# A change to a kernel

A Trainium2 kernel in Tile. Each change is traced through the code before it is run; then its result is given, and at the end why.

## The inputs

From the reference program:

~~~python
D_MODEL = 1024
BATCH = 1
SEQ = 256
DEPTH = 2
CHUNK = 64
HEAD_DIM = 64
N_HEADS = D_MODEL // HEAD_DIM
DECAY_LORA = 64
AAA_LORA = 64
GATE_LORA = 128
GN_EPS = 64e-5
RMS_EPS = 1e-6
Q_BLOCK = 128
D_FF = 3584
N_EXPERTS = 8
TOP_K = 2
MOE_ROW_BLOCK = 256
N_A = (DEPTH + 1) // 2
N_B = DEPTH // 2
kernel_name = 'hybrid_rwkv7_fox_moe_trunk'
_drawn_inputs = setup_inputs
def setup_inputs(seed: int = 0) -> dict:
    key = jax.random.key(seed)
    ks = iter(jax.random.split(key, 40))
    f32 = jnp.float32
    D, H, N, F, E = D_MODEL, N_HEADS, HEAD_DIM, D_FF, N_EXPERTS
    nrm = lambda shape, s: jax.random.normal(next(ks), shape, f32) * s
    uni = lambda shape, lo, hi: jax.random.uniform(next(ks), shape, f32, lo, hi)
    return {
        'x': nrm((BATCH, SEQ, D), 1.0),
        'norm_g': 1.0 + nrm((DEPTH, 2, D), 0.02),
        'final_g': 1.0 + nrm((D,), 0.02),
        'rwkv_mu': uni((N_A, 6, D), 0.0, 1.0),
        'rwkv_w_rkv': nrm((N_A, 3, D, D), D ** -0.5),
        'rwkv_w0': uni((N_A, D), -5.0, 1.0),
        'rwkv_w1': nrm((N_A, D, DECAY_LORA), D ** -0.5),
        'rwkv_w2': nrm((N_A, DECAY_LORA, D), 0.5 * DECAY_LORA ** -0.5),
        'rwkv_a0': nrm((N_A, D), 0.1),
        'rwkv_a1': nrm((N_A, D, AAA_LORA), D ** -0.5),
        'rwkv_a2': nrm((N_A, AAA_LORA, D), 0.5 * AAA_LORA ** -0.5),
        'rwkv_g1': nrm((N_A, D, GATE_LORA), D ** -0.5),
        'rwkv_g2': nrm((N_A, GATE_LORA, D), GATE_LORA ** -0.5),
        'rwkv_k_k': 0.85 + nrm((N_A, D), 0.02),
        'rwkv_k_a': 1.0 + nrm((N_A, D), 0.02),
        'rwkv_r_k': nrm((N_A, H, N), 0.1),
        'rwkv_gn_g': 1.0 + nrm((N_A, D), 0.02),
        'rwkv_gn_b': nrm((N_A, D), 0.02),
        'rwkv_w_o': nrm((N_A, D, D), D ** -0.5),
        'fox_w_in': nrm((N_B, D, 4 * D + H), D ** -0.5),
        'fox_b_f': uni((N_B, H), 1.0, 4.0),
        'fox_q_gain': 1.0 + nrm((N_B, N), 0.02),
        'fox_k_gain': 1.0 + nrm((N_B, N), 0.02),
        'fox_w_o': nrm((N_B, D, D), D ** -0.5),
        'ffn_w_gu': nrm((N_A, D, 2 * F), D ** -0.5),
        'ffn_w_down': nrm((N_A, F, D), F ** -0.5),
        'moe_w_router': nrm((N_B, D, E), D ** -0.5),
        'moe_w_gu': nrm((N_B, E, D, 2 * F), D ** -0.5),
        'moe_w_down': nrm((N_B, E, F, D), F ** -0.5),
    }
def setup_inputs(seed=0):
    import zlib
    import numpy as np
    out = dict(_drawn_inputs(seed))
    spreads = {}
    factors = {'final_g': 2.779,
     'rwkv_k_k': 3.128,
     'rwkv_gn_b': 3.929,
     'fox_q_gain': 8.0,
     'fox_k_gain': 4.17}
    for name, (base, spread) in spreads.items():
        noise = np.random.default_rng([zlib.crc32(name.encode()), seed]).standard_normal(out[name].shape)
        drawn = base * np.exp(spread * noise) if base else spread * noise
        out[name] = __import__('jax').numpy.asarray(drawn.astype(out[name].dtype))
    for name, factor in factors.items():
        out[name] = (out[name] * factor).astype(out[name].dtype)
    return out
~~~

## The kernel

This version passes the check below. Parts that the changes do not touch are left out, as marked.

~~~python
import math
from contextlib import ExitStack
import numpy as np
import concourse.bass as bass
import concourse.tile as tile
from concourse import mybir
from concourse._compat import with_exitstack
F32 = mybir.dt.float32
F32R = mybir.dt.float32r
I32 = mybir.dt.int32
AF = mybir.ActivationFunctionType
ALU = mybir.AluOpType
# ... lines 13 to 15 left out
D = 1024
# ... lines 17 to 20 left out
E = 8
KB = D // 128
# ... lines 23 to 38 left out
    after={'v': 'r'},
# ... lines 40 to 56 left out
for _n, _w in (("ident", 128), ("tri_in", 128), ("tri_ex", 128), ("gmask", 128), ("cind", 2), ("odd16", 1),
# ... lines 58 to 64 left out
def make_consts():
# ... lines 66 to 71 left out
    same = (p // 64) == (j // 64)
    put("ident", p == j)
# ... lines 74 to 91 left out
def tile_trunk(ctx: ExitStack, tc: tile.TileContext, x, norm_g, final_g, mu, w_rkv, w0, w1, w2, a0, a1, a2,
               g1, g2, k_k, k_a, r_k, gn_g, gn_b, w_o, f_w_in, f_bf, f_qg, f_kg, f_wo, ff_gu, ff_dn,
               m_wr, m_gu, m_dn, cst, out, stages=("rwkv", "ffn", "fox", "moe", "fin")):
    nc = tc.nc
    cpool = ctx.enter_context(tc.tile_pool(name="cpool", bufs=1))
    spool = ctx.enter_context(tc.tile_pool(name="spool", bufs=2))
    psum = ctx.enter_context(tc.tile_pool(name="psum", bufs=8, space=PSUM))
    dpool = ctx.enter_context(tc.tile_pool(name="dpool", bufs=1, space=DRAM))
    def ps(name="ps"):
        return psum.tile([128, 512], F32, name=name, tag="ps")
    res = [cpool.tile([128, D], F32, name=f"res{t}") for t in range(2)]
    nc.sync.dma_start(res[0], x[0, 0:128, :])
# ... lines 104 to 108 left out
    def cc(n, lo=0, hi=None, parts=slice(0, 128)):
        a, b = _C[n]
        for rng, t in ctile.items():
            if rng[0] <= a and b <= rng[1]:
                return t[parts, a - rng[0] + lo:(b if hi is None else a + hi) - rng[0]]
        raise KeyError(n)
    nc.sync.dma_start(res[1], x[0, 128:256, :])
    load_consts(cpool, C_RWKV)
    ident = cc("ident")
# ... lines 118 to 121 left out
    NV = 12
    vstack = ExitStack()
    vstack.enter_context(tc.using_default_side("right"))
    vrow = vstack.enter_context(tc.tile_pool(name="vrowp", bufs=1)).tile([NV, D], F32, name="vrow")
# ... lines 126 to 129 left out
    vt = cpool.tile([128, KB, NV], F32, name="vt")
    pv = ps("pv")
    for k in range(KB):
        nc.tensor.transpose(pv[:, k * NV:(k + 1) * NV], vrow[:, k * 128:(k + 1) * 128], ident[:NV, :NV])
    nc.vector.tensor_copy(vt, pv[:, :KB * NV].rearrange("p (k v) -> p k v", v=NV))
    vstack.close()
    def vcol(row, k):
        return vt[:, k, row:row + 1]
    kpn = lambda w: w.rearrange("(k p) n -> p k n", p=128)
    class Weights:
# ... lines 140 to 144 left out
        def load(self):
            while self.free and self.nd < len(self.specs):
# ... lines 147 to 150 left out
                self.raw.append((t, pool))
# ... lines 152 to 161 left out
        def split_next(self):
# ... lines 163 to 165 left out
            self.out.append(hl)
            self.nsp += 1
            if pool is not self.once:
                self.free.append(pool)
# ... lines 170 to 176 left out
    def split(src, hi, lo):
        nc.scalar.copy(hi, src)
        nc.vector.tensor_tensor(lo, src, hi.bitcast(F32), ALU.subtract)
    def mm3(o, lh, ll, rh, rl, first, last):
        nc.tensor.matmul(o, lh, rh, start=first, stop=False)
        nc.tensor.matmul(o, lh, rl, start=False, stop=False)
        nc.tensor.matmul(o, ll, rh, start=False, stop=last)
    def mm3s(o, wh, wl, xh, xl, first, last):
        nc.tensor.matmul(o, wh, xh, start=first, stop=False)
        nc.tensor.matmul(o, wh, xl, start=False, stop=False)
        nc.tensor.matmul(o, wl, xh, start=False, stop=last)
    def rms_stats(t):
        ss = spool.tile([128, 2], F32, name="ss", tag="ss", bufs=4)
        for i in range(2):
            nc.scalar.activation(ps("junk"), res[t][:, i * 512:(i + 1) * 512], AF.Square, accum_out=ss[:, i:i + 1])
        rs = spool.tile([128, 1], F32, name="rs", tag="rs", bufs=4)
        nc.vector.tensor_scalar(rs, ss[:, 1:2], 1.0 / D, RMS_EPS, ALU.mult, ALU.add)
        nc.scalar.activation(rs, ss[:, 0:1], AF.Sqrt, bias=rs, scale=1.0 / D)
        nc.vector.reciprocal(rs, rs)
        return rs
    def rms_T(uT, grow, t):
        n = KB // len(uT)
        rs = rms_stats(t)
        for hf in range(2):
            xn = spool.tile([128, 512], F32, name="xn", tag="xn")
            nc.scalar.activation(xn, res[t][:, hf * 512:(hf + 1) * 512], AF.Copy, scale=rs)
            p = ps("ptr")
            for j in range(4):
                nc.tensor.transpose(p[:, j * 128:(j + 1) * 128], xn[:, j * 128:(j + 1) * 128], ident)
            for i in range(4 // n):
                k = hf * 4 + i * n
                nc.vector.tensor_tensor(
                    uT[k // n][:, :, t * 128:(t + 1) * 128],
                    p[:, i * n * 128:(i + 1) * n * 128].rearrange("p (j t) -> p j t", t=128),
                    vt[:, k:k + n, grow:grow + 1].to_broadcast([128, n, 128]), ALU.mult)
    class Norm:
        def __init__(self, grow, u32, uh=None, ul=None):
            self.grow, self.u32, self.uh, self.ul = grow, u32, uh, ul
            self.rs, self.ss, self.late = [None] * 2, {}, []
# ... lines 216 to 223 stand in the diff
            rs, ss = self.rs[t], self.ss[t]
            nc.vector.tensor_scalar(rs, ss[:, 1:2], 1.0 / D, RMS_EPS, ALU.mult, ALU.add)
            nc.scalar.activation(rs, ss[:, 0:1], AF.Sqrt, bias=rs, scale=1.0 / D)
            nc.vector.reciprocal(rs, rs)
        def rows(self, t, hf):
            ts = slice(t * 128, (t + 1) * 128)
            p = ps("ptr")
            for j in range(4):
                k = hf * 4 + j
                nc.tensor.transpose(p[:, j * 128:(j + 1) * 128], res[t][:, k * 128:(k + 1) * 128], ident)
            u = self.u32[hf][:, :, ts]
            nc.vector.tensor_tensor(u, p.rearrange("p (j t) -> p j t", t=128),
                                    vt[:, hf * 4:hf * 4 + 4, self.grow:self.grow + 1].to_broadcast([128, 4, 128]),
                                    ALU.mult)
            if self.uh is not None:
                split(u, self.uh[hf][:, :, ts], self.ul[hf][:, :, ts])
        def added(self, t, hf):
            self.flush()
            self.late.append((t, hf))
        def flush(self):
            for t, hf in self.late:
                with tc.high_priority(offset=AHEAD):
                    self.rows(t, hf)
                    self.stat(t, hf)
                    if hf == 1:
                        self.scale(t)
            self.late = []
        def all(self):
            for t in range(2):
                for hf in range(2):
                    self.added(t, hf)
            self.flush()
        def across(self, pool):
            p = ps("prs")
            for t in range(2):
                nc.tensor.matmul(p[:, t * 128:(t + 1) * 128], self.rs[t].to_broadcast([128, 128]), ident,
                                 start=True, stop=True)
            rsb = pool.tile([128, T], F32, name="rsb")
            nc.vector.tensor_copy(rsb, p[:, 0:T])
# ... lines 263 to 266 left out
    def add_res(t, nh, p):
        cs = slice(nh * 512, (nh + 1) * 512)
        with tc.high_priority(offset=AHEAD):
            nc.vector.tensor_tensor(res[t][:, cs], res[t][:, cs], p, ALU.add)
    def out_proj_part(pw, W, k0, a, lhs, norm=None):
        ws = [W.get() for _ in range(2)]
        for t in range(2):
            for nh in range(2):
# ... lines 275 to 277 left out
                if k0 + a == KB:
                    add_res(t, nh, pw[t][nh])
                    norm.added(t, nh)
# ... lines 281 to 287 left out
    def ffn_specs():
        sp = []
        for c in range(7):
            for gu in range(2):
                for kh in range(2):
                    n0 = gu * F + c * 512
                    sp.append((kpn(ff_gu[0])[:, kh * 4:kh * 4 + 4, n0:n0 + 512], (4, 512)))
        return sp + [(dn_view(ff_dn[0])[c], (2, D)) for c in range(14)]
    def fox_specs():
# ... lines 297 to 299 left out
        for c in range(4):
            n0 = 3 * D + c * 256
            sp.append((kpn(f_w_in[0])[:, :, n0:n0 + 256], (8, 256)))
        return sp + op_specs(f_wo[0], 4)
    CH = [(0, 1024), (1024, 1024), (2048, 1024), (3072, 512)]
    def expert_specs(wg, wd):
        sp = []
        for n0, w in CH:
            a = 2048 // w
            for gu in range(2):
                for i in range(KB // a):
                    sp.append((kpn(wg)[:, i * a:(i + 1) * a, gu * F + n0:gu * F + n0 + w], (a, w)))
        dn = dn_view(wd)
        return sp + [(dn[c], (2, D)) for c in range(14)]
    def rwkv():
        es = ExitStack()
        qpool = es.enter_context(tc.tile_pool(name="rq", bufs=8))
        xpool = es.enter_context(tc.tile_pool(name="rx", bufs=2))
        mpool = es.enter_context(tc.tile_pool(name="rm", bufs=2))
        wsp = es.enter_context(tc.tile_pool(name="rws", bufs=OPT["sb"]))
        upool = es.enter_context(tc.tile_pool(name="ru", bufs=OPT["nu"]))
        lpool = es.enter_context(tc.tile_pool(name="rl", bufs=2))
        wraw = es.enter_context(tc.tile_pool(name="rwr", bufs=4))
        U2 = lambda shape, name, dt=F32: upool.tile(shape, dt, name=name, tag="u")
        h3 = lambda a: a.rearrange("p (h d) -> p h d", d=HD)
        half = lambda c: slice(64 * (c % 2), 64 * (c % 2) + 64)
# ... lines 326 to 332 left out
        def free(n, kind):
            stock[kind].extend([now[0]] * n)
# ... lines 335 to 338 left out
        def weave(parts):
# ... lines 340 to 353 left out
            while live:
                best = None
                for it in list(live):
                    while it[3] is not None and it[3][0] in "WBUQ":
# ... lines 358 to 370 left out
                    if it[3] is None:
# ... lines 372 to 381 left out
                    if best is None or t < best[0] - OPT["slack"]:
                        best = t, it
                if best is None:
                    assert it[3] is None, ["no part can go on", {k: len(v) for k, v in stock.items()},
# ... lines 386 to 395 left out
                else:
                    end = t + (pe_cost(t, cost, 1.0 if weight is None else weight) if eng == "P" else cost)
# ... lines 398 to 408 left out
        hw = lpool.tile([65, T], F32, name="hw", bufs=1)
        ha = lpool.tile([65, T], F32, name="ha", bufs=1)
        hg = lpool.tile([128, T], F32, name="hg", bufs=1)
        nc.gpsimd.memset(hw[64:65, :], 1.0)
        nc.gpsimd.memset(ha[64:65, :], 1.0)
        def lora_w(parts, name):
            w = qpool.tile([128, KB, 128], F32, name=name, tag="Q")
            wm = qpool.tile([128, KB, 128], F32, name=name + "m", tag="Q")
            for src, n, c0, m in parts:
                nc.scalar.dma_start(w[:, :, c0:c0 + m], kpn(src))
                nc.vector.tensor_tensor(wm[:, :, c0:c0 + m], w[:, :, c0:c0 + m],
                                        vt[:, :, 4 + n:5 + n].to_broadcast([128, KB, m]), ALU.mult)
# ... lines 421 to 432 left out
        def lora_wa():
            yield "B", 1
            p = []
            yield from lora1(lwa, p.append)
# ... lines 437 to 443 left out
        def lora_g():
# ... lines 445 to 447 left out
            yield from lora1(lg, p.append)
# ... lines 449 to 512 left out
        def weights():
            ns = []
            for i, key in enumerate(wkey):
# ... lines 516 to 522 left out
                ns.append(i)
# ... lines 524 to 532 left out
        def mm(o, x, w, first, last):
            if w[1] is None:
# ... lines 535 to 539 left out
        def project():
            for n, (key, nh) in enumerate(OPT["proj"]):
                yield "B", 2
                pp = [ps("pp") for _ in range(2)]
                for i in range(4):
                    yield "W", ("w", n * 4 + i), ("x", key, i)
                    x = xs[key, i]
                    for t in range(2):
                        yield "P", 1.72 if x[1] is None else 1.3
                        for j in range(2):
                            sl = (slice(None), j, slice(t * 128, t * 128 + 128))
                            mm(pp[t], [None if a is None else a[sl] for a in x],
                               [None if a is None else a[:, j, :] for a in wts[n * 4 + i]],
# ... lines 553 to 556 left out
                    if last(2, "x", key, i) and (key != "k" or i % 2 == 1):
                        free(1 if x[1] is None else 2, "Q" if key == "k" else "U")
# ... lines 559 to 580 left out
        def bonus(nh, t):
# ... lines 582 to 584 left out
            nc.gpsimd.tensor_tensor(h3(v), h3(v), bsum[nh, t][:, :, None].to_broadcast([128, 8, HD]), ALU.mult)
# ... lines 586 to 591 left out
        def decay_w(nh):
# ... lines 593 to 595 left out
            cs = slice(nh * 512, (nh + 1) * 512)
            w2s, a2s = U2([65, 512], "w2s"), U2([65, 512], "a2s")
            yield "D", (0.4, 0.05, 0.4, 0.05, 0.73, 0.73, 0.73)
            nc.scalar.dma_start(w2s[0:64, :], w2[0][:, cs])
            nc.scalar.dma_start(w2s[64:65, :], w0[:, cs])
            nc.scalar.dma_start(a2s[0:64, :], a2[0][:, cs])
            nc.scalar.dma_start(a2s[64:65, :], a0[:, cs])
# ... lines 603 to 606 left out
            Mab[nh] = mpool.tile([64, 4, 8, 64], F32, name="Mab")
            nhc[nh] = w2s, a2s, kkb, kab, rkb
            mark("dw", nh)
        def operands(nh, t):
# ... lines 611 to 613 left out
            ts = slice(t * 128, (t + 1) * 128)
# ... lines 615 to 649 left out
            nc.scalar.activation(sq, kk, AF.Square)
# ... lines 651 to 664 left out
            nc.vector.tensor_tensor(h3(kk), h3(kk), rn[:, :, None].to_broadcast([128, 8, HD]), ALU.mult)
# ... lines 666 to 696 left out
            bsum[nh, t] = lpool.tile([128, 8], F32, name="bs", tag=f"bs{nh}{t}", bufs=1)
# ... lines 698 to 700 left out
        def transposed(nh, t, src, o):
# ... lines 702 to 704 left out
            for j in range(4):
                js = slice(j * 128, (j + 1) * 128)
                nc.tensor.transpose(pa[:, js], src[:, js], ident)
# ... lines 708 to 713 left out
        def bkt(nh, t):
            yield "W", ("BK", nh, t)
            for c in (2 * t, 2 * t + 1):
# ... lines 717 to 719 left out
                for j in range(4):
                    js = slice(j * 128, (j + 1) * 128)
                    nc.tensor.transpose(pb[:, js], BK[nh, c][:, js], ident)
# ... lines 723 to 729 left out
        def grams(nh, t):
            for c in (2 * t, 2 * t + 1):
# ... lines 732 to 734 left out
                for par in range(2):
# ... lines 736 to 743 left out
                    h4 = slice(par * 4, par * 4 + 4)
                    for r0, t0, t1, dst in ((0, 0, 64, Mab[nh][:, c, h4, :]), (0, 64, 128, Mrb[nh, c][:, h4, :]),
                                            (64, 0, 128, q[64:128, :, c % 2, :])):
                        yield "V", cost_v(4 * (t1 - t0))
                        mk = cc("gmask", t0, t1, parts=slice(r0, r0 + 64))
                        nc.vector.tensor_tensor(dst, pg3[r0:r0 + 64, :, t0:t1],
                                                mk[:, None, :].to_broadcast([64, 4, t1 - t0]), ALU.mult)
# ... lines 751 to 753 left out
        def solve(nh):
# ... lines 755 to 757 left out
            rows = lambda b: slice(32 * b, 32 * b + 32)
# ... lines 759 to 767 left out
            pr = [slice(0, 64), slice(64, 128)]
# ... lines 769 to 774 left out
            for s in range(1, 31):
                n, w = (s + 1) // 2, 31 - s
                yield "V", 0.25 + 2 * n * w / 960
                tm = lpool.tile([128, 128], F32, name="tm", tag="tm", bufs=2)
                tm = tm[:, 0:n * w].rearrange("p (a b) -> p a b", b=w)
                nc.vector.tensor_tensor(tm, W[:, 0:n, s:s + 1].to_broadcast([128, n, w]),
                                        U[:, s:s + 1, s + 1:32].to_broadcast([128, n, w]), ALU.mult)
# ... lines 782 to 797 left out
            for hf in range(2):
                hq = slice(16 * hf, 16 * hf + 16)
# ... lines 800 to 808 left out
                for j in range(16):
                    nc.tensor.matmul(pB[0:32, j * 32:(j + 1) * 32], m2[rows(0), 16 * hf + j, rows(1)], x11[:, j, :],
# ... lines 811 to 814 left out
                for j in range(16):
                    nc.tensor.matmul(pW[0:32, j * 32:(j + 1) * 32], bsb[:, j, :], w22[:, 16 * hf + j, :],
# ... lines 817 to 821 left out
                for c in (2 * hf, 2 * hf + 1):
                    mark("solve", nh, c)
        def chain(nh, par):
            g3 = lambda a: h3(a)[:, par:8:2, :]
            yield "W", ("v", nh)
            for c in range(4):
# ... lines 828 to 837 left out
                PCb = PC[nh][:, par:8:2, c:c + 1].to_broadcast([64, 4, 64])
# ... lines 839 to 844 left out
                if c < 3:
                    yield "G", cost_g(256), "i"
                    sp = lpool.tile([64, 4, 64], F32, name="sp", tag="sp", bufs=3)
                    nc.gpsimd.tensor_tensor(sp, g3(v)[0:64], PCb, ALU.mult)
                yield "A", cost_a(256)
                rh = lpool.tile([64, 256], F32, name="rh", tag="rh", bufs=3)
# ... lines 851 to 858 left out
                if c < 3:
# ... lines 860 to 866 left out
                    tmp = lpool.tile([64, 4, 64], F32, name="st", tag="st", bufs=2)
# ... lines 868 to 880 left out
        def gates(nh):
# ... lines 882 to 902 left out
        def finish(nh, t):
            yield "W", ("chain", nh, 0, 2 * t + 1), ("chain", nh, 1, 2 * t + 1), ("gate", nh), ("bonus", nh, t)
            y = yt[nh, t]
            yield "U", 4
            st = lpool.tile([128, 16], F32, name="gst", tag="gst", bufs=3)
            mean, rstd = st[:, 0:8], st[:, 8:16]
            yield "V", 2 * cost_v(512) + 0.07
            nc.vector.tensor_reduce(mean, h3(y), AX.X, ALU.add)
            nc.vector.tensor_scalar(mean, mean, 1.0 / HD, None, ALU.mult)
            nc.vector.tensor_tensor(h3(y), h3(y), mean[:, :, None].to_broadcast([128, 8, HD]), ALU.subtract)
            yield "A", cost_a(512)
            sq = U2([128, 512], "ysq")
            nc.scalar.activation(sq, y, AF.Square)
            yield "V", cost_v(512), "i"
            nc.vector.tensor_tensor(y, y, gnb[nh], ALU.mult)
            yield "V", cost_v(512)
            nc.vector.tensor_reduce(rstd, h3(sq), AX.X, ALU.add)
            yield "A", 0.2, "q"
            nc.scalar.activation(rstd, rstd, AF.Sqrt, bias=epsr[:, 0:1], scale=1.0 / HD)
            yield "V", 0.07 + 2 * cost_v(512)
            nc.vector.reciprocal(rstd, rstd)
            nc.vector.tensor_tensor(h3(y), h3(y), rstd[:, :, None].to_broadcast([128, 8, HD]), ALU.mult)
            nc.vector.tensor_tensor(y, y, vsb[nh, t], ALU.add)
            yield "B", 1
            yield "P", 0.44
            p = ps("pz")
            ts = slice(t * 128, (t + 1) * 128)
            for j in range(4):
                nc.tensor.transpose(p[:, j * 128:(j + 1) * 128], y[:, j * 128:(j + 1) * 128], ident)
            yield "V", 0.85
            z = U2([128, 4, 128], "z")
            for j in range(4):
                nc.vector.scalar_tensor_tensor(z[:, j, :], p[:, j * 128:(j + 1) * 128], vcol(10, nh * 4 + j),
                                               gT[nh, j // 2][:, j % 2, ts], ALU.add, ALU.mult)
            free(1, "B")
            zh[nh, t] = U2([128, 4, 128], f"zh{nh}{t}", F32R)
            zl[nh, t] = U2([128, 4, 128], f"zl{nh}{t}", F32R)
            yield "A", cost_a(512)
            nc.scalar.copy(zh[nh, t], z)
            yield "V", cost_v(512)
            nc.vector.tensor_tensor(zl[nh, t], z, zh[nh, t].bitcast(F32), ALU.subtract)
            free(6 if last(2, "fin", nh) else 4, "U")
            mark("fin", nh, t)
        def outp():
            pw = None
            n = len(wkey) - 8
            for i in range(0, 8, 2):
                if i % 4 == 0:
                    yield "W", ("fin", i // 4, 0), ("fin", i // 4, 1)
                if pw is None:
# ... lines 953 to 972 left out
        parts = dict(c00=chain(0, 0), c01=chain(0, 1), c10=chain(1, 0), c11=chain(1, 1), s0=solve(0), s1=solve(1),
                     d=diff(), h=lora_wa(), hg=lora_g(), xk=mixed("k", 1), xr=mixed("r", 0), xv=mixed("v", 2),
                     w=weights(), L=loads(), F=project(), ev=evacuate(), O=outp(),
                     g0=gates(0), g1=gates(1), D0=decay_w(0), D1=decay_w(1))
        for nh in range(2):
            for t in range(2):
                parts.update({f"o{nh}{t}": operands(nh, t), f"b{nh}{t}": bkt(nh, t), f"m{nh}{t}": grams(nh, t),
                              f"f{nh}{t}": finish(nh, t), f"v{nh}{t}": bonus(nh, t)})
# ... lines 981 to 984 left out
    def ffn(W, npool, next_norm):
        es = ExitStack()
        pool = es.enter_context(tc.tile_pool(name="ff", bufs=1, reuse_waits="tile"))
        W.split_ahead()
        norm = Norm(1, *norm_tiles(npool))
        norm.all()
        uh, ul = norm.uh, norm.ul
        rot = es.enter_context(tc.tile_pool(name="ffr", bufs=2, reuse_waits="tile"))
# ... lines 993 to 995 left out
        for c in range(7):
            pgu = [[ps("pgu") for _ in range(2)] for _ in range(2)]
            for gu in range(2):
                ws = [W.get() for _ in range(2)]
                for t in range(2):
                    ts = slice(t * 128, (t + 1) * 128)
# ... lines 1002 to 1009 left out
            for t in range(2):
                sg = spool.tile([128, 512], F32, name="sg", tag="xn")
                nc.scalar.activation(sg, pgu[0][t], AF.Silu, scale=norm.rs[t])
                hm = rot.tile([128, 512], F32, name="hm")
                nc.vector.scalar_tensor_tensor(hm, pgu[1][t], norm.rs[t], sg, ALU.mult, ALU.mult)
                def transposes(c=c, t=t, hm=hm):
                    p = ps("pht")
                    for j in range(4):
                        nc.tensor.transpose(p[:, j * 128:(j + 1) * 128], hm[:, j * 128:(j + 1) * 128], ident)
                    ts = slice(t * 128, (t + 1) * 128)
                    split(p.rearrange("p (j t) -> p j t", j=4), hh[c][:, :, ts], hl[c][:, :, ts])
                late.append(transposes)
        acc = [[ps("acc") for _ in range(2)] for _ in range(2)]
        norm2 = next_norm()
        for cs_ in [[c] for c in range(12)] + [[12, 13]]:
            ws = {c: W.get() for c in cs_}
            for t in range(2):
                ts = slice(t * 128, (t + 1) * 128)
                for nh in range(2):
                    ns = slice(nh * 512, (nh + 1) * 512)
# ... lines 1030 to 1043 left out
    def fox(W, npool, norm, norm2):
        es = ExitStack()
        pool = es.enter_context(tc.tile_pool(name="fx", bufs=1, reuse_waits="tile"))
        rot = es.enter_context(tc.tile_pool(name="fxr", bufs=2, reuse_waits="tile"))
# ... lines 1048 to 1052 left out
        gains = pool.tile([64, 2], F32, name="gains")
        nc.gpsimd.dma_start(gains[:, 0:1], f_qg.rearrange("o d -> d o"))
        nc.gpsimd.dma_start(gains[:, 1:2], f_kg.rearrange("o d -> d o"))
        nc.gpsimd.tensor_scalar(gains[:, 0:1], gains[:, 0:1], HD ** -0.5, None, ALU.mult)
        u32, uh, ul = norm.u32, norm.uh, norm.ul
        rs = norm.rs
# ... lines 1059 to 1062 left out
        def forget():
            for t in range(2):
# ... lines 1065 to 1070 left out
                nc.vector.scalar_tensor_tensor(z, p[:, 0:H], rs[t], bfb, ALU.mult, ALU.add)
# ... lines 1072 to 1086 left out
        def tokmajor(sink):
            pp = [ps("pp") for _ in range(2)]
            ws = [W.get() for _ in range(2)]
            for t in range(2):
                ts = slice(t * 128, (t + 1) * 128)
# ... lines 1092 to 1096 left out
        def qk_norm(t, pp):
            sq = ps("sq")
            nc.scalar.activation(sq, pp, AF.Square, scale=rs[t])
# ... lines 1100 to 1103 left out
            nc.vector.tensor_scalar(rq, rq, rs[t], None, ALU.mult)
            qn = rot.tile([128, 512], F32, name="qn", tag="qn", bufs=4)
            nc.vector.tensor_tensor(h3(qn), h3(pp), rq[:, :, None].to_broadcast([128, 8, HD]), ALU.mult)
            return qn
        def qk_T(dst, gi, nh, qns):
            for t in range(2):
                p = ps("pqt")
                for j in range(4):
                    nc.tensor.transpose(p[:, j * 128:(j + 1) * 128], qns[t][:, j * 128:(j + 1) * 128], ident)
                for par in range(2):
                    h0 = nh * 8 + par
                    nc.scalar.activation(dst[0:64, h0:h0 + 7:2, t * 128:(t + 1) * 128],
                                         p[par * 64:par * 64 + 64, :].rearrange("p (h t) -> p h t", t=128), AF.Copy,
                                         scale=gains[:, gi:gi + 1])
# ... lines 1118 to 1121 left out
        def og():
            wh, wl = W.get()
            p = ps("pog")
            for fb in range(2):
                fs = slice(fb * 128, (fb + 1) * 128)
# ... lines 1127 to 1130 left out
            nc.vector.tensor_tensor(s, p.rearrange("p (a t) -> p a t", a=2),
                                    rsb[:, None, :].to_broadcast([128, 2, T]), ALU.mult)
            nc.scalar.activation(s, s, AF.Tanh, scale=0.5)
            ogs.append(s)
        S, ST, PO = {}, {}, {}
        def scores(h):
# ... lines 1137 to 1139 left out
            s = S[h] = rot.tile([128, 384], F32, name="s", tag="qn", bufs=4)
            m = rot.tile([128, 4], F32, name="m", tag="m", bufs=4)
            for i, (a, b) in enumerate(((0, 128), (128, 384))):
                mk = cc("amask", 128, 256) if i == 0 else cc("amask")
                nc.vector.tensor_tensor_reduce(out=s[:, a:b], in0=pS[:, a:b], in1=mk, scale=1.0, scalar=-3e38,
                                               op0=ALU.add, op1=ALU.max, accum_out=m[:, i:i + 1])
            nc.vector.tensor_scalar(m[:, 0:2], m[:, 0:2], -1.0, None, ALU.mult)
            for i, (a, b) in enumerate(((0, 128), (128, 384))):
                nc.scalar.activation(s[:, a:b], s[:, a:b], AF.Exp, bias=m[:, i:i + 1], accum_out=m[:, 2 + i:3 + i])
# ... lines 1149 to 1151 left out
        def probT(h):
            s = S.pop(h)
            pT = ps("pT")
            for j in range(3):
                nc.tensor.transpose(pT[:, j * 128:(j + 1) * 128], s[:, j * 128:(j + 1) * 128], ident)
            ST[h] = rot.tile([128, 384], F32, name="sT", tag="sT", bufs=3)
            nc.scalar.copy(ST[h], pT[:, 0:384])
        def values(h):
# ... lines 1160 to 1163 left out
            hs, r = slice(h * 64, (h + 1) * 64), slice(hx * 64, hx * 64 + 64)
            nc.tensor.matmul(po[r, 0:T], vtm[0][:, hs], sT[:, 0:256], start=True, stop=False)
            nc.tensor.matmul(po[r, 128:T], vtm[1][:, hs], sT[:, 256:384], start=False, stop=True)
            if hx == 1:
                of = rot.tile([128, T], F32, name="of")
                nc.vector.scalar_tensor_tensor(of, ogs[pair // 2][:, pair % 2, :], 1.0, po[:, 0:T], ALU.add, ALU.mult)
                if pair % 4 == 0:
                    oh[pair // 4] = npool.tile([128, 4, T], F32R, name=f"oh{pair // 4}", tag=f"u32{pair // 4}")
                split(of, oh[pair // 4][:, pair % 4, :], ol[pair // 4][:, pair % 4, :])
        pend = None
        for gi, dst in ((1, kT), (0, qT)):
            for nh in range(2):
                qns = tokmajor(qk_norm)
                if pend is None:
                    forget()
                else:
                    if gi == 1:
                        cumul()
                        rsb = norm.across(pool)
                    qk_T(*pend)
                pend = (dst, gi, nh, qns)
        for nh in range(2):
            tokmajor(lambda t, pp: nc.scalar.activation(vtm[t][:, nh * 512:(nh + 1) * 512], pp, AF.Copy, scale=rs[t]))
            if nh == 0:
                qk_T(*pend)
        pw = None
        for step in range(H + 3):
            if step < H:
                scores(step)
            if step % 2 == 0 and step < 8:
                og()
            if 2 <= step < H + 2:
                probT(step - 2)
            if 3 <= step:
                values(step - 3)
            if step == 12:
                norm2.u32 = [npool.tile([128, 4, T], F32, name=f"mu32{i}", tag=f"ul{i}") for i in range(2)]
                pw = [[ps("pwo") for _ in range(2)] for _ in range(2)]
                out_proj_part(pw, W, 0, 4, lambda k, t: (oh[0][:, k % 4, t * 128:(t + 1) * 128],
                                                         ol[0][:, k % 4, t * 128:(t + 1) * 128]))
        out_proj_part(pw, W, 4, 4, lambda k, t: (oh[1][:, k % 4, t * 128:(t + 1) * 128],
# ... lines 1205 to 1211 stand in the diff
        W.more(hpool, 3, once=True)
        W.more(mob, NRB)
        pool = es.enter_context(tc.tile_pool(name="mo", bufs=1, reuse_waits="tile"))
        gate = pool.tile([128, 2, E], F32, name="gate")
        pos = pool.tile([128, 2, E], F32, name="pos")
        rot = es.enter_context(tc.tile_pool(name="mor", bufs=2, reuse_waits="tile"))
        small = lambda shape, name: pool.tile(shape, F32, name=name)
        prep = ExitStack()
        prep.enter_context(tc.high_priority(offset=AHEAD))
        lg, rk = small([128, 2, E], "lg"), small([128, 2, E], "rk")
        m1, m2, sel, tm = (small([128, 2, E], n) for n in ("m1", "m2", "sel", "tmE"))
        vv = small([128, 4, 2], "vv")
        B4 = [128, E, E]
        for t in range(2):
            p = ps("plg")
            for k in range(KB):
                nc.tensor.matmul(p[:, 0:E], norm.u32[k // 4][:, k % 4, t * 128:(t + 1) * 128], wr[:, k, :],
                                 start=(k == 0), stop=(k == KB - 1))
            nc.vector.tensor_scalar(lg[:, t, :], p[:, 0:E], norm.rs[t], None, ALU.mult)
            other = lg[:, t, None, :].to_broadcast(B4)
            mine = lg[:, t, :, None].to_broadcast(B4)
            gt, eq = (spool.tile([128, 512], F32, name=n, tag="xn")[:, 0:E * E].rearrange("p (a b) -> p a b", a=E)
                      for n in ("gt", "eq"))
            nc.vector.tensor_tensor(eq, other, mine, ALU.is_equal)
            nc.vector.tensor_tensor(eq, eq, cc("tie").rearrange("p (a b) -> p a b", a=E), ALU.mult)
            nc.vector.tensor_tensor(gt, other, mine, ALU.is_gt)
            nc.vector.tensor_tensor(gt, gt, eq, ALU.add)
            nc.vector.tensor_reduce(rk[:, t, :], gt, AX.X, ALU.add)
            nc.vector.tensor_scalar(sel[:, t, :], rk[:, t, :], 1.5, None, ALU.is_lt)
        p = ps("pp0")
        nc.tensor.matmul(p[:, 0:E], cc("tri_strict"), sel[:, 0, :], start=True, stop=True)
        nc.tensor.matmul(p[:, E:2 * E], cc("ones"), sel[:, 0, :], start=True, stop=False)
        nc.tensor.matmul(p[:, E:2 * E], cc("tri_strict"), sel[:, 1, :], start=False, stop=True)
        nc.vector.scalar_tensor_tensor(pos, p[:, 0:2 * E].rearrange("p (t e) -> p t e", e=E), 1.0, sel,
                                       ALU.add, ALU.mult)
        nc.vector.tensor_scalar(pos, pos, 1.0, None, ALU.subtract)
        uh, ul = ([npool.tile([128, D], F32R, name=f"m{n}{t}", tag=f"{n}{t}") for t in range(2)] for n in ("uh", "ul"))
        for hf in range(2):
            cs = slice(hf * 512, (hf + 1) * 512)
            p = ps("pgb")
            for j in range(4):
                nc.tensor.matmul(p[:, j * 128:(j + 1) * 128],
                                 vt[:, hf * 4 + j, 3:4].to_broadcast([128, 128]), ident, start=True, stop=True)
            for t in range(2):
                u = spool.tile([128, 512], F32, name="mu_", tag="xn")
                nc.vector.scalar_tensor_tensor(u, res[t][:, cs], norm.rs[t], p, ALU.mult, ALU.mult)
                split(u, uh[t][:, cs], ul[t][:, cs])
        def gates():
# ... lines 1260 to 1270 left out
            nc.vector.tensor_tensor(gate, m1, vv[:, 3, :, None].to_broadcast([128, 2, E]), ALU.mult)
            nc.vector.tensor_tensor(tm, m2, vv[:, 2, :, None].to_broadcast([128, 2, E]), ALU.mult)
            nc.vector.tensor_tensor(gate, gate, tm, ALU.add)
        p = ps("pcn")
        for t in range(2):
            nc.tensor.matmul(p[:, 0:E], cc("ones"), sel[:, t, :], start=(t == 0), stop=(t == 1))
        cnti = pool.tile([1, E], I32, name="cnti")
        nc.vector.tensor_copy(cnti, p[0:1, 0:E])
        short = small([128, E], "short")
        nc.vector.tensor_scalar(short, p[:, 0:E], 64.5, None, ALU.is_lt)
        fold = pool.tile([128, 128], F32R, name="fold")
        nc.vector.tensor_copy(fold[:, 0:127:2], ident[:, 1:128:2])
        nc.vector.tensor_scalar(fold[:, 1:128:2], ident[:, 1:128:2], 0.0, None, ALU.mult)
        evens = ident.rearrange("p (s a) -> p a s", a=2)
        slots = pool.tile([128, 2, 128], F32, name="slots")
        prep.close()
        def gather(pcols, shorts):
            n = len(pcols)
            ohs = npool.tile([128, 2, 2, 2, 128], F32R, name="ohs", tag="u320")
# ... lines 1290 to 1295 left out
            g = rot.tile([128, KB, 2, 128, 2], F32R, name="xg", bufs=1)
# ... lines 1297 to 1307 left out
            for i in range(n):
                for t in range(2):
                    nc.tensor.transpose(po[:, (i * 2 + t) * 128:(i * 2 + t + 1) * 128], ohs[:, 1, t, i, :].bitcast(F32),
                                        ident)
# ... lines 1312 to 1316 left out
        def pair(W, many, blocks, lhs, out, arms, todo):
            ws = [W.get() for _ in range(2)]
            def passes(short):
# ... lines 1320 to 1327 left out
                for f in arms:
                    f(short)
            if many is None:
                passes(False)
            else:
                with tc.If(many > 64) as arm:
                    passes(False)
                with arm.Else():
                    passes(True)
            for f in todo:
                f()
        def folded(p, b):
            gc = npool.tile([128, 512], F32R, name="gc", tag=f"u32{b}")
            nc.scalar.copy(gc, p)
            return lambda short: short and mm(p, fold, gc, last=True)
        def up_chunk(c, W, g, i, many, todo, arms):
            n0, w = CH[c]
            nb, a = w // 512, 2048 // w
            todo, arms = list(todo), list(arms)
            pgu, sgs, pht = [], [], []
            def first_half():
                for b in range(nb):
                    sg = spool.tile([128, 512], F32, name="sg", tag="xn")
                    nc.scalar.activation(sg, pgu[0][b], AF.Silu)
                    sgs.append(sg)
# ... lines 1353 to 1355 left out
            def transposes(is_short):
                pht[:] = pht or [ps("pht") for _ in range(nb)]
                for b in range(nb):
                    for j in range(4):
# ... lines 1360 to 1362 left out
                        else:
                            nc.tensor.transpose(o, x, ident)
# ... lines 1365 to 1368 left out
            for gu in range(2):
                p = [ps("pgu") for _ in range(nb)]
                pgu.append(p)
                for q in range(KB // a // 2):
                    blocks = [(ti, j, (q * 2 + ti) * a + j) for ti in range(2) for j in range(a)]
                    pair(W, many, blocks, lambda k: g[:, k, i], p, arms.pop(0) if arms else [],
                         ([first_half] if gu == 1 and q == 0 else []) + (todo.pop(0) if todo else []))
                arms = [[folded(x, b) for b, x in enumerate(p)] + (arms.pop(0) if arms else [])]
            return [[second_half], [parts]], [arms[0], [transposes]]
        def down(W, many, todo, arms):
            acc = [ps("acc") for _ in range(2)]
            todo, arms = list(todo), list(arms)
            for q in range(7):
                blocks = [(ti, j, (q * 2 + ti) * 2 + j) for ti in range(2) for j in range(2)]
                pair(W, many, blocks, lambda f: hidden(f // 4)[:, f % 4], acc, arms.pop(0) if arms else [],
                     todo.pop(0) if todo else [])
            return acc
        def scatter(acc, ohT, i, gcol):
            y = [npool.tile([128, 2, 512], F32R, name="y", tag=f"u32{nh}") for nh in range(2)]
            for nh in range(2):
                split(acc[nh], y[nh][:, 0], y[nh][:, 1])
            for t in range(2):
                for nh in range(2):
                    cs = slice(nh * 512, (nh + 1) * 512)
                    p = ps("psc")
                    nc.tensor.matmul(p, ohT[:, i, t, :], y[nh][:, 0], start=True, stop=False)
                    nc.tensor.matmul(p, ohT[:, i, t, :], y[nh][:, 1], start=False, stop=True)
                    nc.vector.scalar_tensor_tensor(res[t][:, cs], p, gcol(t), res[t][:, cs], ALU.mult, ALU.add)
        hx = []
        def hidden(c):
            while len(hx) <= c:
                t = (hpool if hx else pool).tile([128, 2, 4, 128, 2], F32R, name="hx", tag="raw" if hx else "hx")
                hx.extend((t[:, 0], t[:, 1]))
            return hx[c]
        def most():
            mx = pool.tile([128, 1], F32, name="mx")
            nc.vector.tensor_reduce(mx, pos.rearrange("p t e -> p (t e)"), AX.X, ALU.max)
            p = ps("pmx")
            nc.tensor.transpose(p[0:1, 0:128], mx, ident)
            mi = pool.tile([1, 1], F32, name="mi")
            nc.vector.tensor_reduce(mi, p[0:1, 0:128], AX.X, ALU.max)
            mii = pool.tile([1, 1], I32, name="mii")
            nc.vector.tensor_copy(mii, mi)
            return nc.values_load(mii, min_val=0, max_val=T - 1)
        ec = pool.tile([128, 1], F32, name="ec")
        nc.gpsimd.memset(ec, 0.0)
        pcol = lambda e: lambda t: pos[:, t, e:e + 1]
        with tc.high_priority(offset=AHEAD):
            g = gather([pcol(0), pcol(1)], [short[:, 0:1], short[:, 1:2]])
        todo, arms = [[gates]], []
        for e in range(E):
            many = nc.values_load(cnti[0:1, e:e + 1], engines=(mybir.EngineType.PE,), min_val=0, max_val=T)
            for c in range(len(CH)):
                todo, arms = up_chunk(c, W, g[1], e % 2, many, todo, arms)
            nxt = {}
            if e % 2 == 1 and e + 1 < E:
                todo.append([lambda: nxt.update(g=gather([pcol(e + 1), pcol(e + 2)], [short[:, e + 1:e + 2], short[:, e + 2:e + 3]]))])
            acc = down(W, many, todo, arms)
            todo, arms = [[lambda acc=acc, o=g[0], e=e: scatter(acc, o, e % 2, lambda t: gate[:, t, e:e + 1])]], []
            g = nxt.get("g", g)
            if e == 0:
                top = most()
        for fs in todo:
# ... lines 1432 to 1439 stand in the diff
                pg = rot.tile([128, 2, 2], F32, name="pg")
                for t in range(2):
                    nc.vector.tensor_scalar(pick[:, t, :], cc("iota", 0, E), ec, None, ALU.is_equal)
                for i, src in ((0, pos), (1, gate)):
                    nc.vector.tensor_tensor(prod, pick, src, ALU.mult)
                    nc.vector.tensor_reduce(pg[:, i, :], prod, AX.X, ALU.add)
                nc.vector.tensor_scalar(ec, ec, 1.0, None, ALU.add)
                nc.vector.tensor_scalar(pg[:, 0, :], pg[:, 0, :], 128.0, None, ALU.subtract)
                g = gather([lambda t: pg[:, 0, t:t + 1]], [cc("iota", 0, 1)])
                dyn = lambda w: w[0, bass.ds(e, 1)].rearrange("o d n -> (o d) n")
                W2 = Weights([wraw] * NRA + [mob] * NRB, W.sp, expert_specs(dyn(m_gu), dyn(m_dn)), 2)
                todo, arms = [], []
# ... lines 1452 to 1458 stand in the diff
            rwkv()
    wes = ExitStack()
    tpool = lambda name, bufs: tc.tile_pool(name=name, bufs=bufs, reuse_waits="tile")
    fpool = wes.enter_context(tpool("fn", 1))
    wraw = wes.enter_context(tpool("wraw", NRA))
    specs = []
    if "ffn" in stages:
        specs += ffn_specs()
    if "fox" in stages:
        specs += fox_specs()
    if "moe" in stages:
        for e in range(E):
            specs += expert_specs(m_gu[0, e], m_dn[0, e])
    wsp = [wes.enter_context(tpool("wsph", NWH)), wes.enter_context(tpool("wspl", NWL))]
    W = Weights([wraw] * NRA, wsp, specs, 2)
    W.load()
    mpool = wes.enter_context(tpool("mn", 1))
    wr = mpool.tile([128, KB, E], F32, name="wr")
# ... lines 1477 to 1488 stand in the diff
        norm_fox = ffn(W, fpool, next_norm)
    else:
        norm_fox = next_norm()
        norm_fox.all()
    if "fox" in stages:
        fox(W, fpool, norm_fox, norm_moe)
    else:
# ... lines 1496 to 1522 stand in the diff
        'moe_w_router', 'moe_w_gu', 'moe_w_down']
_OUTS = [((1, 256, 1024), 'float32')]
def kernel(**inputs):
    import numpy as _np
    import concourse.bacc as _bacc
    import concourse.tile as _tile
    from concourse import mybir as _mybir
    from concourse.bass_utils import run_bass_kernel_spmd as _run
    nc = _bacc.Bacc("TRN2", target_bir_lowering=False, num_devices=1)
    arrays, args = {}, []
    for name in _INS + ['consts']:
        a = make_consts() if name == 'consts' else _np.ascontiguousarray(inputs[name])
        arrays[f"in_{name}_dram"] = a
        args.append(nc.dram_tensor(f"in_{name}_dram", a.shape, _mybir.dt.from_np(a.dtype), kind="ExternalInput").ap())
    for i, (shape, dtype) in enumerate(_OUTS):
        dt = _mybir.dt.from_np(_np.dtype(dtype))
        args.append(nc.dram_tensor(f"out_{i}_dram", shape, dt, kind="ExternalOutput").ap())
    with _tile.TileContext(nc) as tc:
        tile_trunk(tc, *args)
    r = _run(nc, [arrays], core_ids=[0])
    return r.results[0]["out_0_dram"]
~~~

## The check

Each version is built for the chip and then run in the instruction-level simulator with its race detector on. The run must end, and the outputs must be finite and agree with the reference within bounds. A version can fail by a data race, a semaphore race, a deadlock, NaN or inf, wrong values, a read of memory that it has not written, or a refusal by the build. The simulator fills memory that was never written with NaN and refuses most reads of bytes that still belong to an earlier tile. Tile gives a tile its slot at its first write; tiles of one tag take their slots in the order in which the code first writes them, while other ready work may be reordered; a deadlock over slots is found when the kernel is built. The race detector takes semaphore waits and drains, with what follows from them, as order. Queue order serves between TensorE's matmuls and transposes, except in the row-tile case below; on another engine it does not order a compute instruction's write after an earlier compute instruction's read, whatever the distance. It also counts as data races, when nothing orders them, two engines on one PSUM bank and 32-partition quadrant, reads included; two matmuls from different row tiles of one tiling mode into one bank and quadrant; and two Pool instructions in which different Q7 cores both read or both write the same 16 partitions, the cores being counted from each operand's start partition. A wait on an engine's compute instruction covers its earlier compute instructions. Most reads of SBUF or PSUM bytes last written under another tensor's name are refused, padding included.

## Change 1, to the kernel above

~~~diff
--- before.py
+++ after.py
@@ -216,8 +216,8 @@
         def stat(self, t, hf):
             if hf == 0 and t not in self.ss:
                 self.ss[t] = spool.tile([128, 2], F32, name="ss", tag="ss", bufs=4)
-            nc.scalar.activation(ps("junk"), res[t][:, hf * 512:(hf + 1) * 512], AF.Square,
-                                 accum_out=self.ss[t][:, hf:hf + 1])
+            junk = ps("junk") if self.grow is not None else spool.tile([128, 512], F32, name="junk", tag="xn")
+            nc.scalar.activation(junk, res[t][:, hf * 512:(hf + 1) * 512], AF.Square, accum_out=self.ss[t][:, hf:hf + 1])
         def scale(self, t):
             if self.rs[t] is None:
                 self.rs[t] = spool.tile([128, 1], F32, name="rs", tag="rs", bufs=4)
@@ -1205,7 +1205,7 @@
                                                  ol[1][:, k % 4, t * 128:(t + 1) * 128]), norm2)
         norm2.flush()
         es.close()
-    def moe(W, npool, mpool, norm, last_stats):
+    def moe(W, npool, mpool, norm, last_gains, finish):
         es = ExitStack()
         mob = es.enter_context(tc.tile_pool(name="mob", bufs=NRB, reuse_waits="tile"))
         hpool = es.enter_context(tc.tile_pool(name="mhp", bufs=3, reuse_waits="tile"))
@@ -1432,8 +1432,9 @@
             for f in fs:
                 f()
         nc.scalar.activation(small([128, 1], "pre"), acc[1][:, 0:1], AF.Sqrt, bias=epsq, scale=0.0)
-        last_stats()
-        with tc.If(top > 127):
+        with tc.If(top < 128) as arm:
+            finish(last_gains())
+        with arm.Else():
             with tc.For_i(0, E, 1) as e:
                 pick = rot.tile([128, 2, E], F32, name="pick")
                 prod = rot.tile([128, 2, E], F32, name="prod")
@@ -1452,7 +1453,7 @@
                 for c in range(len(CH)):
                     todo, arms = up_chunk(c, W2, g[1], 0, None, todo, arms)
                 scatter(down(W2, None, todo, arms), g[0], 0, lambda t: pg[:, 1, t:t + 1])
-            last_stats()
+            finish(last_gains())
         es.close()
     if "rwkv" in stages:
         with tc.manual_schedule():
@@ -1477,12 +1478,28 @@
     load_consts(mpool, C_MOE)
     nc.gpsimd.dma_start(wr, kpn(m_wr[0]))
     fin = Norm(None, None)
-    def last_stats():
+    def last_gains():
+        ps_ = []
         if "fin" in stages:
-            for t in range(2):
+            for hf in range(2):
+                p = ps("pfg")
+                for j in range(4):
+                    nc.tensor.matmul(p[:, j * 128:(j + 1) * 128],
+                                     vt[:, hf * 4 + j, 11:12].to_broadcast([128, 128]), ident, start=True, stop=True)
+                ps_.append(p)
+        return ps_
+    def finish(gains):
+        for t in range(2):
+            if "fin" in stages:
                 for hf in range(2):
                     fin.stat(t, hf)
                 fin.scale(t)
+            for hf in range(2):
+                cs = slice(hf * 512, (hf + 1) * 512)
+                o = res[t][:, cs]
+                if "fin" in stages:
+                    nc.vector.scalar_tensor_tensor(o, o, fin.rs[t], gains[hf], ALU.mult, ALU.mult)
+                nc.sync.dma_start(out[0, t * 128:(t + 1) * 128, cs], o)
     norm_moe = Norm(3, None)
     next_norm = lambda: Norm(2, *norm_tiles(fpool))
     if "ffn" in stages:
@@ -1496,27 +1513,10 @@
         norm_moe.u32 = [fpool.tile([128, 4, T], F32, name=f"mu32{i}", tag=f"ul{i}") for i in range(2)]
         norm_moe.all()
     if "moe" in stages:
-        moe(W, fpool, mpool, norm_moe, last_stats)
+        moe(W, fpool, mpool, norm_moe, last_gains, finish)
     if "moe" not in stages:
-        last_stats()
+        finish(last_gains())
     wes.close()
-    if "fin" in stages:
-        gains = []
-        for hf in range(2):
-            p = ps("pfg")
-            for j in range(4):
-                nc.tensor.matmul(p[:, j * 128:(j + 1) * 128],
-                                 vt[:, hf * 4 + j, 11:12].to_broadcast([128, 128]), ident, start=True, stop=True)
-            gains.append(p)
-    opool = ctx.enter_context(tc.tile_pool(name="out", bufs=4))
-    for t in range(2):
-        for hf in range(2):
-            cs = slice(hf * 512, (hf + 1) * 512)
-            o = res[t][:, cs]
-            if "fin" in stages:
-                o = opool.tile([128, 512], F32, name="o")
-                nc.vector.scalar_tensor_tensor(o, res[t][:, cs], fin.rs[t], gains[hf], ALU.mult, ALU.mult)
-            nc.sync.dma_start(out[0, t * 128:(t + 1) * 128, cs], o)
 _INS = ['x', 'norm_g', 'final_g', 'rwkv_mu', 'rwkv_w_rkv', 'rwkv_w0', 'rwkv_w1', 'rwkv_w2', 'rwkv_a0', 'rwkv_a1',
         'rwkv_a2', 'rwkv_g1', 'rwkv_g2', 'rwkv_k_k', 'rwkv_k_a', 'rwkv_r_k', 'rwkv_gn_g', 'rwkv_gn_b', 'rwkv_w_o',
         'fox_w_in', 'fox_b_f', 'fox_q_gain', 'fox_k_gain', 'fox_w_o', 'ffn_w_gu', 'ffn_w_down',
~~~

### Trace

1. The diff, hunk by hunk.
- `stat`: for `grow is None`, the discarded Square output moves from PSUM tag "ps" to `spool` tag "xn", [128,512] F32.
- `moe` signature: takes `last_gains, finish`.
- End of `moe`: the unconditional `last_stats()` and `tc.If(top > 127)` become `tc.If(top < 128)` with `finish(last_gains())`, then an Else.
- The Else holds the old loop and its own `finish(last_gains())`.
- `last_gains`: two "ps" tiles `pfg`, eight matmuls.
- `finish`: stats, scale, in-place scaling of `res[t]`, and four DMAs on `nc.sync` to `out`.
- Tail: the call without moe changes; the gains, the pool "out" and the old output loop go.

2. Does every value of `top` lead to exactly one complete output? `top` comes from `nc.values_load(mii, min_val=0, max_val=T - 1)`, an integer from 0 to 255. With `top` = 127, the first arm runs; the old condition 127 > 127 was false too. With 128, the Else runs, and the old condition was true. The loop gathers positions after subtracting 128, so it is needed only from position 128 on. The conditions are complementary. `top` is bound at `if e == 0`, which always executes. `with arm.Else()` directly follows its If, and the name `arm` is bound there. No value escapes.

3. Which engines see the branch? The load for `many` names PE only, while `top` is loaded with no `engines` argument and already served an If containing gathers, vector work and DMAs. The first arm needs PE, ACT, DVE and SP. The register is not narrowed by the diff.

4. `junk` in SBUF. `fin = Norm(None, None)` has `grow` None, so the new branch applies to it. `norm_moe` has 3 and the other visible norms have 1 and 2, so they keep PSUM. The destination is written by ScalarE with F32 and read by nobody. ScalarE may write SBUF, and `accum_out` is an SBUF column as before. Size: "xn" tiles elsewhere are already [128,512] F32, so the slot does not grow.

5. Can "xn", with two slots, lock? `finish` writes four junk tiles, t=0 hf=0, t=0 hf=1, t=1 hf=0, t=1 hf=1. The third takes the slot of the first, whose only accessor is its own activation. Earlier holders are `xn`, `sg`, `gt`, `eq` and `mu_`, all consumed before the end of `down` for e=7. The `todo` scatter after the experts uses `y` from `npool`, not "xn". In the Else, `sg` holders of the loop end within `up_chunk`'s callbacks and the following `down`. No tile waits on a later one.

6. PSUM slots. In the first arm `last_gains` takes 2 of 8. Before it, `acc[0]` and `acc[1]` are last read by the scatter's `split` and by the `pre` activation, both issued before the If; the four `psc` tiles are each read by their add. With junk out of PSUM, no further "ps" tile is wanted while the two gains are held. For t=1 the gains are read last, then released. In the Else they are made afresh after the loop, when its `acc` and `psc` tiles are done. The arm's demand is 2, so there is no cycle.

7. Are `ss` and `rs` written before read in each arm? This is the delicate place. `fin.ss[0]` is made at the first trace of `finish`, inside the If arm; in the Else `t not in self.ss` is false, so the same tile object serves. At run time the Else would not have executed the If arm's write. But its own `fin.stat(t, 0)` and `fin.stat(t, 1)` write columns 0 and 1, and `tensor_scalar(rs, ss[:, 1:2], ...)` writes `rs` before the Sqrt uses it as bias. So no byte depends on the skipped arm, and each is written under the same tile name.

8. Could the slot's earlier owner be unguarded in the Else, since the slot was taken in the other arm? Tag "ss" has 4 slots. The last earlier owners are norm tiles of fox and moe; `norm.rs` of moe is read last in preparing `lg` and `u`. Those reads feed `uh`/`ul`, hence the gathers and `res` updates, which `finish` reads. The data chain orders them. The surviving `pht[:] = pht or [...]` has the same form: its tiles are first written while tracing the long arm and filled at run time by whichever arm is taken, including the short one.

9. In-place scaling. For t=0: stats read `res[0][:, 0:512]` and `[:, 512:1024]`, then `scale(0)`, then `scalar_tensor_tensor(o, o, fin.rs[t], gains[hf], ...)`. Is the Square of the second half disturbed by the first half's write? `rs` needs `ss[:, 1:2]`, so both reads end before either multiply. Half 0 and half 1 are disjoint columns. Output and first input have identical addresses element for element; `gains[hf]` is the only PSUM tensor input and `rs` is a pointer scalar, so the rule of one PSUM tensor input from the Trainium skill's "PSUM — Partial Sum Buffer" page holds. The 2-port perf mode, with its overlap hazard, needs SBUF sources only and a one-source op; this one has a PSUM source.

10. Numbers: the old result was `res * rs * gain`, in the same order, only into another tile. `gains[hf]` for hf=0 uses `vt` rows 0..3, column 11; hf=1 uses 4..7. Each matmul of a broadcast column with `ident` gives gain along the free dimension, with `start=True` and no accumulation to be lost by a later bit clear in the bank. `vt` and `ident` come from `cpool` or its constants, alive throughout.

11. DMA side. The source is `o`, a slice of `res[t]`, after the Vector write; the dependency is tracked on `res[t]`, giving a semaphore wait. The skill's "DMA: Bandwidth & Descriptors" page says completion, not issue, shows that data has landed; nothing later reads or overwrites these bytes in the taken arm. The Else's writes to `res` belong to a path not taken together with it. Both arms write `out`, but only one executes. The kernel-tail drain covers the DMAs.

12. Removed code: the old tail ran after `wes.close()`; now `finish` runs before `es.close()`. It uses `spool`, `psum`, `cpool` only, so closing `es` and `wes` frees nothing it holds. Dropping pool "out" only frees bytes. `last_stats` has no remaining caller; the non-moe path calls `finish(last_gains())`. With "fin" absent, `gains` is empty and never indexed.

13. Weighing: the riskiest access is the shared `ss`/`rs` tile first taken in one arm and used in the other, closed by `fin.stat` and `scale` rewriting them fully in each arm. Next is the in-place `res` update, closed by `scale` depending on both halves' statistics. How the builder merges arms containing output DMAs is not printed and leaves some doubt. The forecast is a pass.

Verdict before the run: it passes the check (chance of passing: 87 in 100).

### Result

The version passed the check. It also gave the right result on a Trainium2 chip.

## Why change 1 passed

A near version deadlocked:

~~~text
DeadlockException: Deadlock detected!
Tile pgx_16042 (needed by I-16012, BassTileLoopBlock from kernel.py::1440) is waiting for a slot of tag 'ps' of pool 'psum' (bufs=8); only 2 of that tag's slots are held (by pfg_15812, pfg_15817), but this control-flow block can't start until as many are free as its body uses.
If the tiles on a line above must be live at the same time, raise bufs= for their tag or give some of them another tag.
  line 1542, in kernel: with _tile.TileContext(nc) as tc:
~~~

From that version to this one:

~~~diff
--- before.py
+++ after.py
@@ -217,6 +217,6 @@
             if hf == 0 and t not in self.ss:
                 self.ss[t] = spool.tile([128, 2], F32, name="ss", tag="ss", bufs=4)
-            nc.scalar.activation(ps("junk"), res[t][:, hf * 512:(hf + 1) * 512], AF.Square,
-                                 accum_out=self.ss[t][:, hf:hf + 1])
+            junk = ps("junk") if self.grow is not None else spool.tile([128, 512], F32, name="junk", tag="xn")
+            nc.scalar.activation(junk, res[t][:, hf * 512:(hf + 1) * 512], AF.Square, accum_out=self.ss[t][:, hf:hf + 1])
         def scale(self, t):
             if self.rs[t] is None:
@@ -1416,5 +1416,5 @@
         with tc.high_priority(offset=AHEAD):
             g = gather([pcol(0), pcol(1)], [short[:, 0:1], short[:, 1:2]])
-        todo, arms, gains = [[gates]], [], []
+        todo, arms = [[gates]], []
         for e in range(E):
             many = nc.values_load(cnti[0:1, e:e + 1], engines=(mybir.EngineType.PE,), min_val=0, max_val=T)
@@ -1424,6 +1424,4 @@
             if e % 2 == 1 and e + 1 < E:
                 todo.append([lambda: nxt.update(g=gather([pcol(e + 1), pcol(e + 2)], [short[:, e + 1:e + 2], short[:, e + 2:e + 3]]))])
-            if e == E - 1:
-                todo += [[], [lambda: gains.extend(last_gains())]]
             acc = down(W, many, todo, arms)
             todo, arms = [[lambda acc=acc, o=g[0], e=e: scatter(acc, o, e % 2, lambda t: gate[:, t, e:e + 1])]], []
@@ -1436,5 +1434,5 @@
         nc.scalar.activation(small([128, 1], "pre"), acc[1][:, 0:1], AF.Sqrt, bias=epsq, scale=0.0)
         with tc.If(top < 128) as arm:
-            finish(gains)
+            finish(last_gains())
         with arm.Else():
             with tc.For_i(0, E, 1) as e:
@@ -1456,5 +1454,5 @@
                     todo, arms = up_chunk(c, W2, g[1], 0, None, todo, arms)
                 scatter(down(W2, None, todo, arms), g[0], 0, lambda t: pg[:, 1, t:t + 1])
-            finish(gains)
+            finish(last_gains())
         es.close()
     if "rwkv" in stages:
~~~

The easiest place to break is the "ps" tag, with `bufs=8` shared by everything in PSUM. `finish` needs both `gains` tiles after the expert loop in the Else, and that loop draws on the same eight slots. The build message gives the rule: a control-flow block cannot start until as many slots are free as its body uses. It is the builder's rule, not a skill page's.

The near version ran `gains.extend(last_gains())` among the last expert's `todo`, before the If. `finish(gains)` then read those tiles after `tc.For_i(0, E, 1)` in the Else. So `pfg_15812` and `pfg_15817` stayed held across the loop. Six slots were left, and the block containing `pgx_16042` needed more. The tiles could not be released until after the loop, and the loop could not start, so the build found a deadlock.

Here `finish(last_gains())` stands in the first arm, and again after the loop's `scatter(down(...))` in the Else. No gain tile is live when the loop starts. Sending `junk` to tag "xn" for `fin` keeps the statistics off "ps" while two gains are held. Whether the version needs that part is not run. The pass on a Trainium2 chip covers the whole version.

The trace in hindsight. The forecast was right. Step 6 decided it: in the Else the gains "are made afresh after the loop", which is the protecting order. It counted the first arm, "The arm's demand is 2", but never asked what the loop block needs free at its start, so the rule itself was missed. Step 5 leaned on left-out lines for when `sg` is consumed (`second_half` is not printed). The pass settles the doubt in step 13 about whether arms that contain output DMAs build. The result does not say which arm ran, so whether step 7's `ss` and `rs` tiles, shared by the two arms, were used at run time in the Else is not shown.

To carry over. When tiles are read after a dynamic loop in Tile, check whether they are first written before it: they hold their slots throughout, and the loop block must find free as many slots of the tag as the tiles made in its body use.
